# A change to a kernel

A Trainium2 kernel in raw Bass. Each change is traced through the code before it is run; then its result is given, and at the end why.

## The inputs

From the reference program:

~~~python
D_MODEL = 1024
BATCH = 1
SEQ = 256
DEPTH = 1
CHUNK = 64
EPS = 1e-6
ROPE_THETA = 10000.0
A_HEADS = 8
A_DK = 64
A_DV = 64
CONV_K = 4
B_HEADS = 8
B_KV_HEADS = 2
B_HD = 64
IDX_HEADS = 8
IDX_HD = 64
TOPK_MAX = 256
N_GROUPS = 4
EXPERTS_PER_GROUP = 4
N_EXPERTS = N_GROUPS * EXPERTS_PER_GROUP
TOPK_IN_GROUP = 2
D_EXPERT = 256
A_QK_W = A_HEADS * A_DK
A_V_W = A_HEADS * A_DV
B_Q_W = B_HEADS * B_HD
B_KV_W = B_KV_HEADS * B_HD
CONV_W = 2 * A_QK_W + A_V_W
IN_SPLITS = (
    ("a_q", A_QK_W), ("a_k", A_QK_W), ("a_v", A_V_W), ("a_z", A_V_W),
    ("a_beta", A_HEADS), ("a_alpha", A_HEADS),
    ("b_q", B_Q_W), ("b_k", B_KV_W), ("b_v", B_KV_W),
    ("i_q", IDX_HEADS * IDX_HD), ("i_k", IDX_HD), ("i_w", IDX_HEADS),
    ("gate_a", D_MODEL), ("gate_b", D_MODEL),
)
D_IN = sum(n for _, n in IN_SPLITS)
PLE_DIM = 256
HG_HEADS = 4
HG_DK = 128
HG_DV = 128
HG_KW = HG_HEADS * HG_DK
HG_VW = HG_HEADS * HG_DV
HG_CHUNK = 64
FOX_HEADS = 8
FOX_DH = 64
FOX_BLOCK = 128
def setup_inputs(seed=0):
    out = dict(first_inputs(seed))
    for name, value in second_inputs(seed + 1).items():
        if name != "x":
            out[name + "_2"] = value
    return out
def setup_inputs(seed=0):
    import zlib
    import numpy as np
    out = dict(_drawn_inputs(seed))
    spreads = {}
    factors = {'b_gate': 7.952,
     'a_norm_g': 3.815,
     'norm2_g': 2.89,
     'b_router_expert': 4.98,
     'norm_mix_g_2': 5.257,
     'hg_lb_logits_2': 8.0,
     'hg_onorm_g_2': 8.0,
     'fox_q_norm_g_2': 8.0,
     'fox_k_norm_g_2': 8.0,
     'norm_ffn_g_2': 15.409,
     'norm_ple_g_2': 200.0,
     'w_ple_gate_2': 23.808,
     'p_2': 8.0,
     'w_ple_proj_2': 8.0}
    for name, (base, spread) in spreads.items():
        noise = np.random.default_rng([zlib.crc32(name.encode()), seed]).standard_normal(out[name].shape)
        drawn = base * np.exp(spread * noise) if base else spread * noise
        out[name] = jnp.asarray(drawn.astype(out[name].dtype))
    for name, factor in factors.items():
        out[name] = (out[name] * factor).astype(out[name].dtype)
    return out
~~~

## The kernel

This version passes the check below. Parts that the changes do not touch are left out, as marked.

~~~python
from contextlib import ExitStack
import concourse.bass as bass
from concourse import mybir
F32 = mybir.dt.float32
F32R = mybir.dt.float32r
BF16 = mybir.dt.bfloat16
I32 = mybir.dt.int32
ALU = mybir.AluOpType
ACT = mybir.ActivationFunctionType
X = mybir.AxisListType.X
P = 128
S = 256
# ... lines 13 to 49 left out
def two_block_program(nc, x, positions, norm1_g, w_in, b_gate, conv_w, a_log, dt_bias, a_norm_g,
# ... lines 51 to 57 left out
    with ctx:
# ... lines 59 to 135 left out
        after = sb("after", [P, P])
# ... lines 137 to 153 left out
        ps = ctx.enter_context(nc.psum_tensor("ps", [P, 8 * 512], F32))
        def bank(b, n=1):
# ... lines 156 to 266 left out
        gain_mix = small[:, 456:464]
# ... lines 268 to 276 left out
        s_sq, s_ms, s_rt_n, s_xn, s_xt, s_hhi, s_h = (sem(n) for n in (
# ... lines 278 to 407 left out
                blocks = P // (2 * s)
                m = lvl[:, n, :].rearrange("p (b h r) -> p b h r", b=blocks, h=2)
                pool.memset(m[:, :, 0, :], 0.0)
                step(pool.memset(m[:, :, 1, :], 1.0))
                step(pool.affine_select(out=lvl[:, n, :], in_=lvl[:, n, :], compare_op=ALU.is_ge,
                                        fill=0.0, base=0, pattern=[[-2 * s, blocks], [0, 2 * s]],
                                        channel_multiplier=1))
                pool.affine_select(out=lvl[:, n, :], in_=lvl[:, n, :], compare_op=ALU.is_ge,
                                   fill=0.0, base=s - 1, pattern=[[2 * s, blocks], [0, 2 * s]],
                                   channel_multiplier=-1).then_inc(s_const, 1)
            pool.wait_ge(s_const, 6 + len(LEVELS))
            for c in range(2):
                rows_c = at_chunk(c)[1]
                pool.tensor_copy(upto_c[rows_c], upto[rows_c, rows_c])
                pool.tensor_copy(after_c[rows_c], after[rows_c, rows_c])
                pool.tensor_copy(ident_c[rows_c], ident[rows_c, rows_c]).then_inc(s_const, 1)
                pool.tensor_copy(lvl_c[rows_c], lvl[rows_c, 0:len(C_LEVELS), rows_c]).then_inc(s_const, 1)
            pool.wait_ge(s_const, N_CONST)
            pool.wait_ge(s_inv0, 2)
            for n in range(1, len(C_LEVELS)):
                for t in range(NT):
                    if n >= 3:
                        pool.wait_ge(s_prod_ps, 2 * (n - 3) + t + 1)
                    pool.tensor_tensor(lev[n % 2][:, t], a_t[:, t], mid(lvl_c[:, n, :], HEADS),
                                       ALU.mult).then_inc(s_lev, 1)
            pool.wait_ge(s_rrep, 1)
            for c in range(8):
                pool.wait_ge(s_gate_ev2, c + 1)
                g = gate2[:, 2 * c:2 * c + 2, :]
                pool.tensor_tensor(g, g, mid(root_rep, 2), ALU.mult).then_inc(s_gate_sc, 1)
        @block.scalar
        def _(act):
            n_act, split_at = [0], [0]
            def step(ins):
                n_act[0] += 1
                ins.then_inc(s_act, 1)
                act.wait_ge(s_act, n_act[0])
            def ahead(i, end=N_CH):
                while split_at[0] < min(i + SPL, end):
                    j = split_at[0]
                    _, kt, n = chunks[j]
                    act.wait_ge(w_in_sem[j % RAW], 16 * (j // RAW + 1))
                    if j >= SPL:
                        act.wait_ge(w_used, j - SPL + 1)
                    act.activation(w_hi[:, j % SPL, 0:kt * n], raw[:, j % RAW, 0:kt * n],
                                   ACT.Copy).then_inc(w_high, 1)
                    split_at[0] += 1
            def high(turn, gains, bs=range(4)):
                for b in bs:
                    act.wait_ge(s_xt, 4 * turn + b + 1)
                    for k in (2 * b, 2 * b + 1):
                        src = bank(TURN_BANK[turn][b] if turn else b)
                        act.activation(h_hi[:, k, :], split3(src, 2)[:, k % 2, :], ACT.Copy,
                                       scale=gains[:, k:k + 1]).then_inc(s_hhi, 1)
            def first_norm():
                act.wait_ge(s_const, 2)
                act.activation(primed, ones[:, 0:1], ACT.Sqrt)
                act.wait_ge(s_x, 16)
                for t in range(NT):
                    act.activation(junk[:, t], x_tok[:, t], ACT.Square,
                                   accum_out=ssq[:, t:t + 1]).then_inc(s_sq, 1)
                act.wait_ge(s_ms, 1)
                act.activation(rms, rms, ACT.Sqrt).then_inc(s_rt_n, 1)
                ahead(-2)
                act.wait_ge(s_chan, 1)
                high(0, chan[:, R_N1:R_N1 + 8])
            def squares(turn, c):
                cols = slice(512 * c, 512 * c + 512)
                act.wait_ge(s_x_half, 2 * (turn - 1) + c + 1)
                for t in range(NT):
                    act.activation(junk[:, t, cols], x_tok[:, t, cols], ACT.Square,
                                   accum_out=ssq4[:, c, t:t + 1]).then_inc(s_sq, 1)
            def norm(n, turn, row, between=lambda: None):
                act.activation(primed, ones[:, 0:1], ACT.Sqrt)
                gains = chan[:, row:row + 8]
                high(turn, gains, (0, 1))
                squares(turn, 0)
                high(turn, gains, (2, 3))
                between()
                squares(turn, 1)
# ... lines 488 to 499 stand in the diff
                    for t in range(NT):
                        act.activation(junk2[:, t, cols], xg[:, t, cols], ACT.Square,
                                       accum_out=ssg4[:, c, t:t + 1]).then_inc(s_sq, 1)
                act.wait_ge(s_ms, 4)
                act.activation(rms4, rms4, ACT.Sqrt).then_inc(s_rt_n, 2)
            for r, v in ((R_N1, norm1_g), (R_N2, norm2_g), (R_NMIX, norm_mix_g_2),
                         (R_NFFN, norm_ffn_g_2), (R_NPLE, norm_ple_g_2), (R_BG, b_gate)):
                n = v.shape[1] // P
                act.dma_start(rows[r:r + n, :], v[0].rearrange("(r p) -> r p", p=P)).then_inc(s_rows, 16)
            act.dma_start(rows[R_CONV:R_CONV + 48, :],
                          conv_w[0].rearrange("k (c p) -> (k c) p", p=P)).then_inc(s_rows, 16)
            act.dma_start(rows[R_LB:R_LB + 8, :],
                          hg_lb_logits_2.rearrange("k (c p) -> (k c) p", p=P)).then_inc(s_rows, 16)
            act.dma_start(rows[R_FIN:R_FIN + 8, :],
                          final_norm_g.rearrange("(r p) -> r p", p=P)).then_inc(s_rows, 16)
            with nc.allow_non_contiguous_dma("256 positions, one word each"):
                act.dma_start(pos_i[:, :], positions[0].rearrange("(t p) -> p t", p=P)).then_inc(s_pos, 16)
            first_norm()
            ahead(0)
            def conv_silu(c):
                act.wait_ge(s_conv, c + 1)
                act.activation(y_t[:, 2 * c:2 * c + 2, :], y_t[:, 2 * c:2 * c + 2, :],
                               ACT.Silu).then_inc(s_silu_y, 1)
            for c in range(6):
                ahead(CONV[c])
                act.wait_ge(w_used, CONV[c] + 1)
                act.activation(z_t[:, 2 * c:2 * c + 2, 3:S + 3], split3(bank(c % 4), 2),
                               ACT.Copy).then_inc(s_conv_ev, 1)
                if c:
                    conv_silu(c - 1)
            conv_silu(5)
            act.wait_ge(s_rt, 64)
            act.activation(rt_hi[:, :, :], rt_raw[:, :, :], ACT.Copy).then_inc(s_rt_hi, 1)
            def tok_in(b):
                act.wait_ge(w_used, TOK[b][1] + 1)
                act.activation(z_tok[:, :, TOK_BLK * b:TOK_BLK * (b + 1)],
                               split3(bank(4 + 2 * (b % 2), 2), 2)[:, :, 0:TOK_BLK],
                               ACT.Copy).then_inc(s_tok_ev, 1)
            def softplus(n):
                act.wait_ge(s_spe, 2 * n + 1)
                act.activation(sp2, sp2, ACT.Exp).then_inc(s_spx, 1)
                act.wait_ge(s_spe, 2 * n + 2)
                act.activation(sp3, sp3, ACT.Ln).then_inc(s_spm, 1)
            def gate_out(G, c, dst, ev):
                act.wait_ge(w_used, G[c] + 1)
                act.activation(dst[:, 2 * c:2 * c + 2, :], split3(bank(6 + c % 2), 2),
                               ACT.Copy).then_inc(ev, 1)
                if c < 7:
                    ahead(G[c + 1])
            def gate_bias(tile):
                return chan[:, R_BG + tile:R_BG + tile + 1]
            def gate_sigmoid(c):
                act.wait_ge(w_used, GATE[c] + 1)
                for k in range(2):
                    m = act.activation(gate[:, 2 * c + k, :], split3(bank(6 + c % 2), 2)[:, k, :], ACT.Sigmoid,
                                       bias=gate_bias(2 * c + k))
                m.then_inc(s_gate_ev, 1)
            ahead(TOK[0][0])
            act.wait_ge(s_trig, 1)
            act.activation(cs[:, :, :, :], cs[:, :, :, :], ACT.Sin).then_inc(s_sin, 1)
            ahead(TOK[0][1])
            tok_in(0)
            ahead(TOK[1][0])
            for j in range(6):
                act.wait_ge(s_yt, j + 1)
                t, g = j // 3, j % 3
                act.activation(qkv[:, t, 512 * g:512 * g + 512], bank(j % 4), ACT.Copy).then_inc(s_qkv, 1)
            ahead(TOK[1][1])
            act.wait_ge(s_l2s, 1)
            act.activation(nrm, nrm, ACT.Sqrt).then_inc(s_l2r, 1)
            tok_in(1)
            ahead(TOK[2][0])
            act.wait_ge(s_tok_ev, 2)
            act.activation(beta, z_tok[:, :, Z_BETA:Z_BETA + 8], ACT.Sigmoid).then_inc(s_beta, 1)
            softplus(0)
            act.activation(alog, rep[:, C_ALOG:C_ALOG + 8], ACT.Exp).then_inc(s_spm, 1)
            ahead(TOK[2][1])
            tok_in(2)
            ahead(TOK[3][0])
            act.wait_ge(s_gsum, 1)
# ... lines 580 to 828 left out
            ahead(PROJ2[1][0])
            act.wait_ge(s_gate_sc, 8)
            act.activation(gate2[:, :, :], gate2[:, :, :], ACT.Sigmoid).then_inc(s_gate, 16)
            merge_high(PROJ2, 2)
            keep(OUT2)
            norm(4, 3, R_NFFN)
            act.dma_start(p_tok, p_2[0, 0].rearrange("(t p) d -> p t d", p=P)).then_inc(s_p, 16)
            ffn(FFN, N_EXP)
            act.wait_ge(s_p_ps, 1)
            act.activation(o_hi[:, 4:6, :], split3(bank(6), 2), ACT.Copy).then_inc(s_p_hi, 1)
            norm(5, 4, R_NPLE, lambda: ahead(PLEP))
            act.wait_ge(s_rrep, 3)
            for c in range(2):
                ahead(PLEG[c][0])
                ahead(PLEG[c][1])
                for t in range(NT):
                    if t == 0:
                        act.wait_ge(s_ple_half, c + 2)
                    else:
                        act.wait_ge(w_used, PLEG[c][1] + 1)
                    act.activation(res[:, t, 512 * c:512 * c + 512], bank(2 * c + t), ACT.Sigmoid,
                                   scale=r_ple[:, t:t + 1]).then_inc(s_plg, 1)
        @block.tensor
        def _(pe):
            def chunk(i):
                pe.wait_ge(w_ready, i + 1)
                _, kt, n = chunks[i]
                return [w[:, i % SPL, 0:kt * n].rearrange("p (k n) -> p k n", k=kt) for w in (w_hi, w_lo)]
            def weights_still(i, outs, a_hi, a_lo, turn=None, ks=None, first=0, last=True):
                hi, lo = chunk(i)
                kt = chunks[i][1]
                whole = ks is None
                ks = range(kt) if whole else ks
                for c, o in enumerate(outs):
                    cols = slice(P * (first + c), P * (first + c) + P)
                    for k in ks:
                        if turn is not None and c == 0:
                            wait_h(turn, k)
                        pe.matmul(o, hi[:, k, cols], a_hi[:, k, :],
                                  start=(k == 0 and (whole or c == 0)), stop=False)
                        pe.matmul(o, hi[:, k, cols], a_lo[:, k, :], start=False, stop=False)
                        last_mm = pe.matmul(o, lo[:, k, cols], a_hi[:, k, :], start=False,
                                            stop=(k == kt - 1 and (whole or c == len(outs) - 1)))
                if last and ks[-1] == kt - 1:
                    last_mm.then_inc(w_used, 1)
            def weights_move(i, outs, a_hi, a_lo, first, end, turn=None, k0=0, sig=None):
                hi, lo = chunk(i)
                kt, n = chunks[i][1:]
                for (t, c), o in outs.items():
                    tok = slice(P * t, P * t + P)
                    cols = slice(512 * c, min(n, 512 * c + 512))
                    for k in range(kt):
                        if turn is not None and t == 0:
                            wait_h(turn, k0 + k)
                        pe.matmul(o, a_hi[:, k, tok], hi[:, k, cols], start=(first and k == 0), stop=False)
                        pe.matmul(o, a_hi[:, k, tok], lo[:, k, cols], start=False, stop=False)
                        last_mm = pe.matmul(o, a_lo[:, k, tok], hi[:, k, cols], start=False,
                                            stop=(end and k == kt - 1))
                return last_mm if sig is False else last_mm.then_inc(w_used if sig is None else sig, 1)
            def turn_x(turn, meanwhile=lambda: None):
                for t in range(NT):
                    pe.wait_ge(s_xn, 2 * turn + t + 1)
                    for b in range(4):
                        for k in (2 * b, 2 * b + 1):
                            m = pe.transpose(split3(bank(b), 2)[:, k % 2, P * t:P * t + P],
                                             xn[:, t, P * k:P * k + P], ident[:, :])
                        if t == NT - 1:
                            m.then_inc(s_xt, 1)
                meanwhile()
            def turn_half(turn, c):
                pe.wait_ge(s_x_half, 2 * (turn - 1) + c + 1)
                for b in (2 * c, 2 * c + 1):
                    for k in (2 * b, 2 * b + 1):
                        for t in range(NT):
                            m = pe.transpose(split3(bank(TURN_BANK[turn][b]), 2)[:, k % 2, P * t:P * t + P],
                                             x_tok[:, t, P * k:P * k + P], ident[:, :])
                    m.then_inc(s_xt, 1)
            def root_rows(b, count):
                pe.wait_ge(s_diag, count)
                for t in range(NT):
# ... lines 909 to 915 stand in the diff
            def repeat_rows():
                pe.wait_ge(s_const, 2)
                pe.wait_ge(s_rep, 176)
                for r in range(3):
                    n = min(512, C_ALL - 512 * r)
                    m = pe.matmul(bank(4 + r)[:, 0:n], ones[0:1, :], rep_row[0:1, 512 * r:512 * r + n],
                                  start=True, stop=True)
                m.then_inc(s_chan_ps, 1)
                pe.matmul(bank(6)[:, 400:432], ones[0:1, :], freq_row[0:1, :], start=True,
                          stop=True).then_inc(s_chan_ps, 1)
            turn_x(0, repeat_rows)
            for c in range(6):
                if c >= 4:
                    pe.wait_ge(s_conv_ev, c - 3)
                b = split3(bank(c % 4), 2)
                weights_still(CONV[c], [b[:, 0, :], b[:, 1, :]], h_hi, h_lo, 0 if c == 0 else None)
            def tok_block(T, b, width, base, between=lambda: None):
                if base + b >= 2:
                    pe.wait_ge(s_tok_ev, base + b - 1)
                outs = {(t, 0): bank(4 + 2 * (b % 2) + t)[:, 0:width] for t in range(NT)}
                weights_move(T[b][0], outs, h_hi, h_lo, True, False)
                between()
                weights_move(T[b][1], outs, h_hi[:, 4:8], h_lo[:, 4:8], False, True)
            def project(PR, n, c, j, qs=range(4)):
                outs = [split3(bank(PROJ_BANK[n][c][j] + q // 2), 2)[:, q % 2, :] for q in qs]
                weights_still(PR[j][c], outs, o_hi[:, 4 * j:4 * j + 4], o_lo[:, 4 * j:4 * j + 4], first=qs[0],
                              last=qs[-1] == 3)
            def mix(PR, OU, n):
                pe.wait_ge(s_bout, 2 * n + 2)
                project(PR, n, 0, 1)
                pe.wait_ge((s_gate_ev, s_gate_ev2)[n], 8)
                for j in ((1,), (0, 1))[n]:
                    project(PR, n, 1, j)
                pe.wait_ge(s_merged, 2 * n + 1)
                for k in range(2):
                    if k == 1:
                        pe.wait_ge(s_merged, 2 * n + 2)
                    a = h_hi[:, 4 * k:4 * k + 4], h_lo[:, 4 * k:4 * k + 4]
                    for c in range(2):
                        outs = {(t, 0): bank(PROJ_BANK[n][0][c] + t) for t in range(NT)}
                        if c == 1 and k == 1:
                            weights_move(OU[c][k], {(0, 0): outs[0, 0]}, *a, False, True, sig=False)
                            turn_half(2 * n + 1, 0)
                            weights_move(OU[c][k], {(1, 0): outs[1, 0]}, *a, False, True)
                        else:
                            weights_move(OU[c][k], outs, *a, k == 0, k == 1)
            def gate_chunk(G, c, ev, ks=None):
                if c >= 2:
                    pe.wait_ge(ev, c - 1)
                b = split3(bank(6 + c % 2), 2)
                weights_still(G[c], [b[:, 0, :], b[:, 1, :]], h_hi, h_lo, None, ks)
            def turn_y(js):
                for j in js:
                    if j >= 4:
                        pe.wait_ge(s_qkv, j - 3)
                    t, g = j // 3, j % 3
                    for c in range(4):
                        m = pe.transpose(bank(j % 4)[:, P * c:P * c + P],
                                         y_t[:, 4 * g + c, P * t:P * t + P], ident[:, :])
                    m.then_inc(s_yt, 1)
            pe.wait_ge(s_chan, 5)
            tok_block(TOK, 0, TOK_BLK, 0)
            pe.wait_ge(s_silu_y, 6)
            pe.wait_ge(s_conv_ev, 6)
            turn_y(range(4))
            outs = {(t, 0): bank(6 + t)[:, 0:TOK_BLK] for t in range(NT)}
            weights_move(TOK[1][0], outs, h_hi, h_lo, True, False)
            turn_y(range(4, 6))
            weights_move(TOK[1][1], outs, h_hi[:, 4:8], h_lo[:, 4:8], False, True)
            tok_block(TOK, 2, TOK_BLK, 0)
            pe.wait_ge(s_const, N_CONST)
            pe.wait_ge(s_glog, 1)
            pe.wait_ge(s_qkv, 4)
            for n, mask in enumerate((upto, after)):
                for c in range(4):
                    t, rows_c = at_chunk(c)
                    o = 16 * n + 8 * t
                    pe.matmul(bank(2)[rows_c, o:o + 8], mask[rows_c, rows_c], glog[rows_c, t, :], start=True, stop=True)
            for c in (1, 2):
                t, rows_c = at_chunk(c)
# ... lines 996 to 1214 left out
            def small_cols(b, cols, ks, turn=None):
                o = bank(b)[0:cols.stop - cols.start, 256:512]
                for k in ks:
                    if turn is not None:
                        wait_h(turn, k)
# ... lines 1220 to 1417 left out
            for j in range(4):
                for c in range(4):
                    b, t = 2 * j + c // 2, c % 2
                    m = pe.transpose(bank((4, 5, 0, 1)[j])[:, P * c:P * c + P],
                                     z2[:, t, Z2_Q + P * b:Z2_Q + P * b + P], ident[:, :])
                m.then_inc(s_fq_ps, 1)
            gate_chunk(GATE2, 3, s_gate_ev2)
            gate_chunk(GATE2, 4, s_gate_ev2)
            pe.wait_ge(s_on, 2)
            turn_out(ho, 2)
            gate_chunk(GATE2, 5, s_gate_ev2)
            pe.wait_ge(s_fq, 4)
            pe.wait_ge(s_fmask, 1)
            pe.wait_ge(s_o_ready, 4)
            for j0 in both_parities(lambda h: qk2_t[:, h // 2, :], lambda h: qk2_t[:, 4 + h // 2, :], None, True):
                t = by_keys(j0)[0]
                for j in (j0, j0 + 1):
                    hs = heads_of(j)
                    for n, h in enumerate(hs):
                        o = split3(bank(j), len(hs))[:, n, :]
                        if t == 1:
                            pe.matmul(o[:, 0:P], ones[:, :], f_mask[:, 0, h, :], start=False, stop=False)
                            pe.matmul(o[:, 0:P], upto[:, :], last(glog[:, 1, h], P),
                                      start=False, stop=False)
                        own = o[:, P * t:P * t + P]
                        pe.matmul(own, upto[:, :], f_mask[:, t, h, :], start=False, stop=False)
                        m = pe.matmul(own, ident_bf[:, :], future_bf[:, :], start=False, stop=(n == len(hs) - 1))
                    m.then_inc(s_fl_ps, 1)
            gate_chunk(GATE2, 6, s_gate_ev2)
            gate_chunk(GATE2, 7, s_gate_ev2)
            turn_probs(prob2, 2)
            prob_times_v(prob2_t, lambda s, h: z2[:, s, Z2_V + HD * h:Z2_V + HD * h + HD], 6)
            project(PROJ2, 1, 0, 0)
            mix(PROJ2, OUT2, 1)
            weights_still(FFN[0][0], first_gate, h_hi, h_lo, 3, range(0, 4))
            turn_half(3, 1)
            weights_still(FFN[0][1], first_up, h_hi, h_lo, None, range(0, 4))
            weights_still(FFN[0][0], first_gate, h_hi, h_lo, 3, range(4, 8))
            root_rows(6, 2)
            weights_still(FFN[0][1], first_up, h_hi, h_lo, None, range(4, 8))
            def turn_p():
                pe.wait_ge(s_p, 16)
                for k in range(2):
                    for t in range(NT):
                        m = pe.transpose(split3(bank(6), 2)[:, k, P * t:P * t + P],
                                         p_tok[:, t, P * k:P * k + P], ident[:, :])
                m.then_inc(s_p_ps, 1)
            ffn(FFN, N_EXP, ((0, 0), (0, 1)), turn_p)
            pe.wait_ge(s_p_ready, 1)
            turn_half(4, 0)
            weights_move(PLEP, {(t, 0): bank(4 + t) for t in range(NT)}, o_hi[:, 4:6], o_lo[:, 4:6],
                         True, True, sig=s_ple_half)
            turn_half(4, 1)
            weights_move(PLEP, {(t, 1): bank(6 + t) for t in range(NT)}, o_hi[:, 4:6], o_lo[:, 4:6], True, True)
            for c in range(2):
                outs = {(t, 0): bank(2 * c + t) for t in range(NT)}
                turn = 4 if c == 0 else None
                weights_move(PLEG[c][0], outs, h_hi, h_lo, True, False, turn)
                weights_move(PLEG[c][1], {(0, 0): bank(2 * c)}, h_hi[:, 4:8], h_lo[:, 4:8], False, True, turn, 4,
                             sig=s_ple_half)
                weights_move(PLEG[c][1], {(1, 0): bank(2 * c + 1)}, h_hi[:, 4:8], h_lo[:, 4:8], False, True)
        @block.vector
        def _(dve):
            n_dve, split_at = [0], [0]
            mult, add_, sub = ALU.mult, ALU.add, ALU.subtract
            def step(ins):
                n_dve[0] += 1
                ins.then_inc(s_dve, 1)
                dve.wait_ge(s_dve, n_dve[0])
            def mark(ins):
                n_dve[0] += 1
                ins.then_inc(s_dve, 1)
                return n_dve[0]
            def ahead(i, end=N_CH):
                while split_at[0] < min(i + SPL, end):
                    j = split_at[0]
                    _, kt, n = chunks[j]
                    dve.wait_ge(w_high, j + 1)
                    dve.tensor_tensor(w_lo[:, j % SPL, 0:kt * n], raw[:, j % RAW, 0:kt * n],
                                      w_hi[:, j % SPL, 0:kt * n].bitcast(F32), sub).then_inc(w_ready, 1)
# ... lines 1498 to 1505 stand in the diff
                                                 h_hi[:, k, :].bitcast(F32), mult, sub).then_inc(s_h, 1)
            def first_norm():
                dve.wait_ge(s_sq, 2)
                dve.tensor_scalar(rms, ssq, 1.0 / DM, EPS, mult, add_).then_inc(s_ms, 1)
                dve.wait_ge(s_rt_n, 1)
                step(dve.reciprocal(rstd, rms))
                for t in range(NT):
                    dve.tensor_scalar(xn[:, t], x_tok[:, t], rstd[:, t:t + 1], None, mult).then_inc(s_xn, 1)
                ahead(-2)
                low(0, chan[:, R_N1:R_N1 + 8])
            def root_of(n, dst):
                dve.wait_ge(s_sq, sum(SQUARES[0:n + 1]))
                step(dve.tensor_tensor(ssq, ssq4[:, 0], ssq4[:, 1], add_))
                dve.tensor_scalar(rms, ssq, 1.0 / DM, EPS, mult, add_).then_inc(s_ms, 1)
                dve.wait_ge(s_rt_n, n + 1)
                step(dve.reciprocal(dst, rms))
            def diagonal(root):
                for t in range(NT):
                    m = dve.tensor_scalar(root_diag[:, t, :], ident[:, :], root[:, t:t + 1], None, mult)
                m.then_inc(s_diag, 1)
            def root_rows(b, count):
                dve.wait_ge(s_rrep_ps, count)
                dve.tensor_copy(root_rep, bank(b)[:, 0:S]).then_inc(s_rrep, 1)
                dve.wait_ge(s_rrep, count)
            def final_and_mix():
                def times_gain(c):
                    cols = slice(512 * c, 512 * c + 512)
                    dve.tensor_tensor(xg[:, :, cols], x_tok[:, :, cols],
                                      mid(rep[:, C_FIN + 512 * c:C_FIN + 512 * c + 512], NT), mult).then_inc(s_xg, 1)
                dve.wait_ge(s_x_half, 4)
                low(2, gain_mix, (0, 1))
                ahead(EXP[N_EXP - 1][2])
                times_gain(0)
                times_gain(1)
                low(2, gain_mix, (2, 3))
                ahead(HGQF[0])
                dve.wait_ge(s_sq, sum(SQUARES[0:4]))
                step(dve.tensor_tensor(ssq, ssq4[:, 0], ssq4[:, 1], add_))
                step(dve.tensor_scalar(rms4[:, 0:2], ssq, 1.0 / DM, EPS, mult, add_))
                dve.tensor_tensor(ssg, ssg4[:, 0], ssg4[:, 1], add_)
                step(dve.tensor_scalar(rms4[:, 2:4], rms4[:, 0:2], EPS, None, mult))
                dve.scalar_tensor_tensor(rms4[:, 2:4], ssg, 1.0 / DM, rms4[:, 2:4], mult, add_).then_inc(s_ms, 2)
                dve.wait_ge(s_rt_n, 4)
                step(dve.reciprocal(rstd4, rms4))
                diagonal(rstd4[:, 2:4])
                dve.wait_ge(s_xt, 12)
                for t in range(NT):
                    m = mark(dve.tensor_scalar(x_tok[:, t], xg[:, t], rstd4[:, t:t + 1], None, mult))
                dve.wait_ge(s_dve, m)
            dve.wait_ge(s_chan_ps, 1)
            dve.tensor_copy(chan[:, :], bank(7)[:, 0:R_ALL]).then_inc(s_chan, 1)
            dve.wait_ge(s_chan, 1)
            first_norm()
            ahead(0)
            dve.wait_ge(s_chan_ps, 3)
            for r in range(3):
                n = min(512, C_ALL - 512 * r)
                dve.tensor_copy(rep[:, 512 * r:512 * r + n], bank(4 + r)[:, 0:n]).then_inc(s_chan, 1)
            dve.tensor_copy(over[:, 0, :], bank(6)[:, 400:432]).then_inc(s_chan, 1)
            dve.tensor_tensor(gain_mix, chan[:, R_FIN:R_FIN + 8], chan[:, R_NMIX:R_NMIX + 8], mult)
            step(dve.memset(z_t[:, :, 0:3], 0.0))
            for c in range(6):
                ahead(CONV[c])
                dve.wait_ge(s_conv_ev, c + 1)
                for k in range(4):
                    for ct in (2 * c, 2 * c + 1):
                        w = chan[:, R_CONV + 12 * k + ct:R_CONV + 12 * k + ct + 1]
                        taps = z_t[:, ct, k:k + S]
                        if k == 0:
                            m = dve.tensor_scalar(y_t[:, ct, :], taps, w, None, mult)
                        else:
                            dve.wait_ge(s_tap, 8 * c + 2 * (k - 1) + ct % 2 + 1)
                            m = dve.scalar_tensor_tensor(y_t[:, ct, :], taps, w, y_t[:, ct, :], mult, add_)
                        m.then_inc(s_tap, 1)
                dve.wait_ge(s_tap, 8 * c + 8)
                dve.nop().then_inc(s_conv, 1)
            ahead(TOK[0][0])
            dve.wait_ge(s_chan, 5)
            dve.wait_ge(s_pos, 16)
            step(dve.tensor_copy(pos_f[:, :], pos_i[:, :]))
# ... lines 1586 to 2168 left out
~~~

## The check

Each version is built for the chip and then run in the instruction-level simulator with its race detector on. The run must end, and the outputs must be finite and agree with the reference within bounds. A version can fail by a data race, a semaphore race, a deadlock, NaN or inf, wrong values, a read of memory that it has not written, or a refusal by the build. The simulator fills memory that was never written with NaN and refuses most reads of bytes that still belong to an earlier tile.

## Change 1, to the kernel above

~~~diff
--- before.py
+++ after.py
@@ -488,12 +488,12 @@
                 act.wait_ge(s_ms, n + 1)
                 act.activation(rms, rms, ACT.Sqrt).then_inc(s_rt_n, 1)
             def final_and_mix():
+                high(2, gain_mix, (0, 1))
+                squares(2, 0)
                 act.activation(primed, ones[:, 0:1], ACT.Sqrt)
-                squares(2, 0)
-                high(2, gain_mix, (0, 1))
                 squares(2, 1)
+                high(2, gain_mix, (2, 3))
                 ahead(HGQF[0])
-                high(2, gain_mix, (2, 3))
                 for c in range(2):
                     cols = slice(512 * c, 512 * c + 512)
                     act.wait_ge(s_xg, c + 1)
@@ -909,7 +909,7 @@
                     m = pe.matmul(bank(b)[:, P * t:P * t + P], ones[:, :], root_diag[:, t, :], start=True, stop=True)
                 m.then_inc(s_rrep_ps, 1)
             def wait_h(turn, k):
-                pe.wait_ge(s_h, 8 * turn + max(k + 1, 2))
+                pe.wait_ge(s_h, 8 * turn + k + 1)
             pe.wait_ge(s_const, 1)
             pe.wait_ge(s_rows, 144)
             pe.transpose(bank(7)[:, 0:R_ALL], rows[:, :], ident[0:R_ALL, 0:R_ALL]).then_inc(s_chan_ps, 1)
@@ -1498,8 +1498,8 @@
                     split_at[0] += 1
             def low(turn, gains, bs=range(4)):
                 for b in bs:
-                    dve.wait_ge(s_hhi, 8 * turn + 2 * b + 2)
                     for k in (2 * b, 2 * b + 1):
+                        dve.wait_ge(s_hhi, 8 * turn + k + 1)
                         src = bank(TURN_BANK[turn][b] if turn else b)
                         dve.scalar_tensor_tensor(h_lo[:, k, :], split3(src, 2)[:, k % 2, :],
                                                  gains[:, k:k + 1],
~~~

### Trace

1. Hunks in order.
 - ACT `final_and_mix`: `high(2, gain_mix, (0, 1))` moves ahead of `squares(2, 0)`, the `primed` Sqrt moves between the squares, and `high(2, gain_mix, (2, 3))` goes before `ahead(HGQF[0])`. It touches h_hi, junk, ssq4, primed, `TURN_BANK[2]`, and s_xt, s_x_half, s_sq, s_hhi.
 - PE `wait_h`: the threshold on s_h goes from `8*turn + max(k+1, 2)` to `8*turn + k + 1`. Only k = 0 changes, from 2 to 1.
 - DVE `low`: one wait per bank at `8*turn + 2*b + 2` becomes one wait per k at `8*turn + k + 1`. It touches s_hhi, h_hi, h_lo and the turned PSUM banks.

2. ACT reorder. Could it wait in a circle? `high(2, .., (0,1))` waits s_xt for 9 and 10. The printed `turn_half(2, 0)` gives these after `s_x_half >= 2*(2-1)+0+1 = 3`, and `squares(2, 0)` waits on the same 3. Turning does not wait on s_sq, so high before squares adds no circular wait. `squares(2, 1)` needs s_x_half 4; `high` for banks 2 and 3 needs s_xt 11 and 12, also after s_x_half 4. DVE waits for s_x_half 4, then runs `low(2, .., (0,1))`, needing s_hhi up to 20, which ACT now supplies earlier.

3. Does moving `ahead(HGQF[0])` starve DVE? DVE runs `ahead(EXP[N_EXP - 1][2])`, times_gain twice, `low(2, .., (2,3))`, then its own `ahead(HGQF[0])`. The new ACT order matches: high for (2,3), then the splits. Counts on s_sq and s_hhi are unchanged, both being raised by ACT in queue order. The PE call site for turn 2 is left out, so nothing more is claimed. `primed` takes `ones`, and its output feeds nothing printed. No fault is shown in this hunk.

4. DVE `low`, values first. Turn 0, b = 0, k = 0: wait s_hhi >= 1, raised by the ACT activation that wrote `h_hi[:, 0, :]`. k = 1: wait 2. Middle, b = 2, k = 4: wait 5. Last, k = 7: wait 8. Each h_hi slice is therefore complete before DVE reads it. The SBUF data dependency holds.

5. And the PSUM operand? In turn 0, `src = bank(b)` on both engines. ACT's `high` issues k = 0 and k = 1 after one `act.wait_ge(s_xt, 4 * turn + b + 1)`, with no wait between them. Completion of k = 0 gives s_hhi = 1. DVE may then read `split3(bank(0), 2)[:, 0, :]`, while ACT reads `split3(bank(0), 2)[:, 1, :]`. Both halves are 256 fp32 words of the same 2 KiB bank, on all four quadrants. The Trainium skill (PSUM) states that ScalarE and VectorE accesses to one bank and quadrant collide even for two reads and even at disjoint columns, and must be guarded by bank. The old threshold 2 meant both ACT reads had ended. The new threshold 1 orders nothing between ACT k = 1 and DVE k = 0. The same pair arises at b = 1 (s_hhi 3), b = 2 (5) and b = 3 (7).

6. Could an earlier event order them by accident? DVE passes `ahead(-2)` before `low`, which waits on w_high. ACT raises w_high in its own `ahead(-2)`, ahead of `high`. That wait says nothing about ACT's k = 1 read. The pair stays unordered.

7. PE `wait_h`. `weights_still(CONV[0], [b[:, 0, :], b[:, 1, :]], h_hi, h_lo, 0)` uses `b = split3(bank(0), 2)`. At k = 0 it now waits s_h >= 1, so h_hi and h_lo slice 0 are ready. But the matmul with start=True then writes bank 0, columns 0:256, while DVE's k = 1 still has to read bank 0, columns 256:512; ACT's k = 1 read may also be running. The previous threshold 2 came after DVE's k = 1, which came after ACT's k = 1. Now PE's write and DVE's read of bank 0 have nothing ordering them. The bytes differ, so the data would not be overwritten: the c = 1 output waits through k = 7 during c = 0. By the skill's rule for PSUM the bank is still shared by a TensorE write and a VectorE read, a collision.

8. Does `chunk(0)` close it? It waits `w_ready >= 1`, raised in DVE `ahead(-2)` or `ahead(0)`. The size of SPL is left out. If chunk 0 were split only by DVE `ahead(0)`, which follows `low`, PE would be held until after the reads. Step 7 thus depends on SPL; step 5 does not.

9. Weighing: SBUF dataflow and counts hold, and no circular wait appears. The first fault is in turn 0 of `low`, where ACT and DVE read the same PSUM bank with no order between them, on every bank and again in each later turn. The PE write into bank 0 is a second possible collision, subject to SPL. The forecast is a PSUM bank conflict reported as a race.

Verdict before the run: it fails with a data race (chance of passing: 7 in 100).

### Result

The version failed with a data race.

~~~text
PsumBankConflict: PSUM bank conflict (core 0): DVE READ(ps) and the earlier Activation READ(ps) both use PSUM bank 0, partitions 0-31, and nothing orders them: the earlier instruction is Activation instruction #17 and engine DVE is only synchronized with Activation instructions through #16.
Prior Instruction I-624 : ACT Activation out=[dt.float32r@h_hi_set+256:[[2048, 128], [1, 256]]] in=[dt.float32@ps_set+256:[[4096, 128], [1, 256]], 0, dt.float32@chan_set+1:[[120, 128], [1, 1]], 0] func=ActivationFunctionType.Copy  update:S[h_high]++1
Current Instruction I-8394 : DVE TensorScalarPtr wait:S[h_high]>=1 out=[dt.float32r@h_lo_set:[[2048, 128], [1, 256]]] in=[dt.float32@ps_set:[[4096, 128], [1, 256]], dt.float32@chan_set:[[120, 128], [1, 1]], dt.float32@h_hi_set:[[2048, 128], [1, 256]]] op0=AluOpType.mult reverse0=False op1=AluOpType.subtract reverse1=False apply_transpose=False is_tensor_scalar_addr=False is_scalar_tensor_tensor=True is_tensor_tensor_scan=False negate_second_output=False  update:S[h_ready]++1
~~~

## Why change 1 failed

Another version passed the same check. Against the failing version:

~~~diff
--- before.py
+++ after.py
@@ -909,7 +909,7 @@
                     m = pe.matmul(bank(b)[:, P * t:P * t + P], ones[:, :], root_diag[:, t, :], start=True, stop=True)
                 m.then_inc(s_rrep_ps, 1)
             def wait_h(turn, k):
-                pe.wait_ge(s_h, 8 * turn + k + 1)
+                pe.wait_ge(s_h, 8 * turn + max(k + 1, 2 - (turn == 2)))
             pe.wait_ge(s_const, 1)
             pe.wait_ge(s_rows, 144)
             pe.transpose(bank(7)[:, 0:R_ALL], rows[:, :], ident[0:R_ALL, 0:R_ALL]).then_inc(s_chan_ps, 1)
@@ -1498,8 +1498,8 @@
                     split_at[0] += 1
             def low(turn, gains, bs=range(4)):
                 for b in bs:
+                    dve.wait_ge(s_hhi, 8 * turn + 2 * b + 2)
                     for k in (2 * b, 2 * b + 1):
-                        dve.wait_ge(s_hhi, 8 * turn + k + 1)
                         src = bank(TURN_BANK[turn][b] if turn else b)
                         dve.scalar_tensor_tensor(h_lo[:, k, :], split3(src, 2)[:, k % 2, :],
                                                  gains[:, k:k + 1],
~~~

In `low`, the changed wait `dve.wait_ge(s_hhi, 8 * turn + k + 1)` is 1 for turn 0, k = 0. ACT's `high` issues its k = 0 and k = 1 reads of one bank under a single `s_xt` wait, each with its own increment of `s_hhi`. The first increment comes from instruction #16, the read of the first half. It releases DVE to read `split3(bank(0), 2)[:, 0, :]` while #17 (I-624, `ps_set+256`) may still be reading the second half. The message shows this: I-8394 waits `S[h_high]>=1` and is synchronized only through #16. The columns differ, but the bank and quadrant are the same.

The rule comes from the Trainium skill (PSUM) and agrees with the message: ScalarE and VectorE may not access one bank × quadrant at once, even as two reads at disjoint columns.

The second hunk restores `8 * turn + 2 * b + 2` before the k loop. Both ACT reads of a bank have then completed before DVE touches it, which cures the conflict.

A chip would be harmed too if the reads overlapped: the skill page reports `PSUM_COLLISION` and mostly wrong read data for such pairs. This kernel was not run on a chip.

The trace in hindsight. The forecast was right. Step 5 decided it, with the exact pair that the message names. The second suspicion, step 7 (PE writing bank 0 after `s_h >= 1` while DVE's k = 1 read is pending), was not reported, so it remains likely rather than shown. The passing version does not have it in turn 0, where `max(k + 1, 2 - (turn == 2))` gives 2 for k = 0. Only turn 2 keeps the early threshold, 17 instead of 18, and that passed in the simulator. Step 8 rested on the left-out value of SPL. Steps 2 and 3 rested partly on left-out call sites of turn 2; the pass, whose ACT order is the changed one, settles that the reorder causes no deadlock in the simulator.

To carry over. When a semaphore threshold is lowered from per bank to per slice, check which other engine's reads or writes of the same PSUM bank and quadrant the old count also covered, because complete data for the slice does not order the neighbouring slice's access.
